# A change to a kernel

A Trainium2 kernel in Tile for eight cores. Each change is traced through the code before it is run; then its result is given, and at the end why.

## The inputs

From the reference program:

~~~python
D_MODEL = 1024
BATCH = 1
SEQ = 1024
DEPTH = 1
CHUNK = 64
D_MIX = D_MODEL
HEAD_DIM = 64
SGU_WIDTH = D_MIX // 4
SGU_HEADS = SGU_WIDTH // HEAD_DIM
SGU_BLOCK = 128
S5_WIDTH = D_MIX // 4
S5_GROUP = 16
S5_N_GROUPS = S5_WIDTH // S5_GROUP
S5_STATE = 64
S5_DT_MIN = 0.001
S5_DT_MAX = 0.1
ATTN_WIDTH = D_MIX // 2
ATTN_HEADS = ATTN_WIDTH // HEAD_DIM
BAND_CHUNKS = 9
BAND = BAND_CHUNKS * CHUNK
MAX_REL = 256
IN_COLS = 2 * SGU_WIDTH + S5_WIDTH + 3 * ATTN_WIDTH
OUT_NORM_GROUP = 64
N_EXPERT_GROUPS = 4
EXPERTS_PER_GROUP = 4
N_EXPERTS = N_EXPERT_GROUPS * EXPERTS_PER_GROUP
TOP_K = 2
D_EXPERT = D_MODEL // 4
EPS = 1e-6
NEG_INF = -1e30
kernel_name = "hybrid_chunk_causal_parallel_heads_hmoe"
~~~

The reference program's inputs, by name, type and shape, before any split over the cores:

~~~text
x: bfloat16 [1, 1024, 1024]
norm_mix: bfloat16 [1, 1024]
w_in: bfloat16 [1, 1024, 2304]
sgu_norm: bfloat16 [1, 256]
sgu_w: bfloat16 [1, 4, 128, 128]
sgu_b: bfloat16 [1, 4, 128]
s5_lambda_re: bfloat16 [1, 16, 64]
s5_lambda_im: bfloat16 [1, 16, 64]
s5_log_dt: bfloat16 [1, 16]
s5_b_re: bfloat16 [1, 16, 64, 16]
s5_b_im: bfloat16 [1, 16, 64, 16]
s5_c_re: bfloat16 [1, 16, 16, 64]
s5_c_im: bfloat16 [1, 16, 16, 64]
s5_d: bfloat16 [1, 256]
s5_glu_w: bfloat16 [1, 256, 256]
s5_glu_b: bfloat16 [1, 256]
q_norm: bfloat16 [1, 64]
k_norm: bfloat16 [1, 64]
rel_bias: bfloat16 [1, 8, 513]
out_norm: bfloat16 [1, 1024]
w_out: bfloat16 [1, 1024, 1024]
norm_ffn: bfloat16 [1, 1024]
router_group_w: bfloat16 [1, 1024, 4]
router_group_b: bfloat16 [1, 4]
router_expert_w: bfloat16 [1, 4, 1024, 4]
router_expert_b: bfloat16 [1, 4, 4]
w_gate: bfloat16 [1, 16, 1024, 256]
w_up: bfloat16 [1, 16, 1024, 256]
w_down: bfloat16 [1, 16, 256, 1024]
~~~

## The kernel

This version passes the check below. Parts that the changes do not touch are left out, as marked.

~~~python
import ml_dtypes
import numpy as np
import concourse.bass as bass
from concourse import mybir
from concourse.libnrt import CoreAddress, get_dma_mask_from_physical, logical_to_physical_core_id
G8 = [list(range(8))]
BF = mybir.dt.bfloat16
F16 = mybir.dt.float16
F32 = mybir.dt.float32
U32 = mybir.dt.uint32
A = mybir.AluOpType
ACT = mybir.ActivationFunctionType
X = mybir.AxisListType.X
EPS = 1e-6
CAP = 64
def input_shard_spec():
    c8 = ("core_a", "core_b", "hbm")
    s = {"rel_bias": (None, c8, None)}
    for k in ("s5_lambda_re", "s5_lambda_im"):
        s[k] = (None, c8, None)
    s["s5_log_dt"] = (None, c8)
    for k in ("s5_b_re", "s5_b_im", "s5_c_re", "s5_c_im"):
        s[k] = (None, c8, None, None)
    s["s5_d"] = (None, c8)
    return s
def _const_table():
    t = np.zeros((128, 1160), np.float32)
    i = np.arange(128)
    t[:, 0:128] = np.eye(128)
    t[:, 128:256] = np.eye(128)[::-1]
    t[:, 256:384] = (i[:, None] <= i[None, :])
    t[:, 384:644] = np.arange(260)[None, :]
    for e in range(4):
        t[e, 644 + 128 * e:644 + 128 * (e + 1)] = 1.0
    return t.astype(ml_dtypes.bfloat16)
def kernel(tc, ins, outs):
    nc = tc.nc
    out = outs[0]
    V, S, T, GP, SP = nc.vector, nc.scalar, nc.tensor, nc.gpsimd, nc.sync
    from contextlib import ExitStack
    with ExitStack() as es:
        E = mybir.EngineType
        es.enter_context(tc.manual_schedule(engines={E.SP, E.PE, E.DVE, E.Activation, E.Pool}))
        pool = es.enter_context(tc.tile_pool(name="sb", bufs=1))
        work = es.enter_context(tc.tile_pool(name="wk", bufs=2))
        psum = es.enter_context(tc.tile_pool(name="ps", bufs=1, space=bass.MemoryType.PSUM))
        def one(shape, dt, name="pone"):
            return psum.tile(shape, dt, name=name, tag="one", bufs=4)
        def big(shape, dt, name="pbig"):
            return psum.tile(shape, dt, name=name, tag="big", bufs=2)
        def sb(shape, dt, name, tag=None):
            return pool.tile(shape, dt, name=name, tag=tag or name)
# ... lines 53 to 64 left out
        GP.dma_start(out=s5p[:, 0:1], in_=ins["s5_lambda_re"][0].rearrange("g p -> (g p)").unsqueeze(1))
        GP.dma_start(out=s5p[:, 1:2], in_=ins["s5_lambda_im"][0].rearrange("g p -> (g p)").unsqueeze(1))
# ... lines 67 to 69 left out
        GP.dma_start(out=crow[:], in_=ct[:, 384:512])
        erow = sb([1, 1024], BF, "erow", "uv")
        GP.dma_start(out=erow[:, 0:384], in_=ins["rel_bias"][0, 0:1, 129:513])
# ... lines 73 to 77 left out
        def bcast_row(eng, name, ap, n):
            t = sb([128, n], BF, name)
            eng.dma_start(out=t[:], in_=ap.partition_broadcast(128))
            return t
# ... lines 82 to 89 left out
        def rsqrt_(ap):
            n = ap.free_size()
            GP.tensor_tensor(out=ap, in0=ap, in1=nhalf[:, 0:n].rearrange("p (a b) -> p a b", a=ap.shape[1])
                             if len(ap.shape) == 3 else nhalf[:, 0:n], op=A.pow)
# ... lines 94 to 113 left out
        edram = nc.dram_tensor("edram", [1, 1024], BF)
        H = sb([128, 640], BF, "H")
        eap = edram[:, :]
        V.tensor_copy(out=erow[:, 384:1024], in_=erow[:, 383:384].broadcast_to([1, 640]))
        GP.dma_start(out=edram[:, :], in_=erow[:])
# ... lines 119 to 153 left out
        def ld(n):
            for _ in range(n):
                if loads:
                    dst, src = loads.pop(0)
                    SP.dma_start(out=dst, in_=src, allow_slow_non_contiguous=True)
# ... lines 159 to 163 left out
        def weight(nm_, e, base):
            return ins[nm_][0, bass.ds(base + e, 1)].rearrange("o (k p) f -> p (o k) f", p=128)
# ... lines 166 to 175 left out
        for e in range(4):
            paced.append((wd[e][:], weight("w_down", e, own)))
        def pace(eng, n=1):
            for _ in range(n):
                if paced:
                    dst, src = paced.pop(0)
                    eng.memset(dst[0:1, 0, 0:1], 0.0)
                    SP.dma_start(out=dst, in_=src)
# ... lines 184 to 188 left out
        PR = sb([128, 2, 9], F32, "PR")
        GP.memset(PR[:, 0, 0:1], 1.0)
        GP.memset(PR[:, 1, 0:1], 0.0)
        SE = sb([128, 2, 8, 2, 16], F32, "SE")
        OE = sb([128, 2, 9, 2, 16], F32, "OE")
        BE = sb([128, 2, 2, 16], F32, "BE")
# ... lines 195 to 199 left out
        TM = sb([128, 2, 4, 32], F32, "TM")
# ... lines 201 to 203 left out
        GP.tensor_tensor(out=xog[:], in0=xoT[:], in1=gT[:, 0:8].unsqueeze(2).broadcast_to([128, 8, 128]), op=A.mult)
        vown, rown = sb([128, 1], F32, "vown"), sb([128, 1], F32, "rown")
        rhalf = sb([128, 1], F32, "rhalf")
        GP.tensor_scalar(out=vown[:], in0=xsf[:, 512:513], scalar1=1.0 / 1024, scalar2=EPS, op0=A.mult, op1=A.add)
        GP.tensor_tensor(out=rown[:], in0=vown[:], in1=nhalf[:, 0:1], op=A.pow)
        GP.tensor_scalar(out=rhalf[:], in0=rown[:], scalar1=0.5, scalar2=None, op0=A.mult)
        vx = sb([128, 8], F32, "vx")
        rstd = sb([128, 8], F32, "rstd")
        GP.tensor_scalar(out=vx[:].unsqueeze(2), in0=xgf[:, :, 512:513], scalar1=1.0 / 1024, scalar2=EPS, op0=A.mult, op1=A.add)
        GP.tensor_tensor(out=rstd[:], in0=vx[:], in1=nhalf[:, 0:8], op=A.pow)
# ... lines 214 to 216 left out
        def c1(j):
            return sc[:, j:j + 1]
        RM = 12582912.0
        P1 = 6.28125
        P2 = float(2 * np.pi - 6.28125)
        LIM = 3.1415925
# ... lines 223 to 256 left out
        def cmul(dre, dim, are, aim, bre, bim, n):
            t = ctmp[:, 0, 0:n]
            u = ctmp[:, 1, 0:n]
            V.tensor_scalar(out=t, in0=aim, scalar1=bim, scalar2=-1.0, op0=A.mult, op1=A.mult)
            V.tensor_scalar(out=u, in0=aim, scalar1=bre, scalar2=None, op0=A.mult)
            V.scalar_tensor_tensor(out=dre, in0=are, scalar=bre, in1=t, op0=A.mult, op1=A.add)
            V.scalar_tensor_tensor(out=dim, in0=are, scalar=bim, in1=u, op0=A.mult, op1=A.add)
# ... lines 264 to 273 left out
        def cexp(dst, pw, n, b, qs=(0, 1)):
            for q in qs:
                p0 = pw[:, q, :].unsqueeze(2).broadcast_to([128, n, 16])
                p1 = pw[:, 1 - q, :].unsqueeze(2).broadcast_to([128, n, 16])
                GP.tensor_tensor(out=t1[:, 0:n, :], in0=p0, in1=b[:, 0, :].unsqueeze(1).broadcast_to([128, n, 16]), op=A.mult)
                GP.tensor_tensor(out=t2[:, 0:n, :], in0=p1, in1=b[:, 1, :].unsqueeze(1).broadcast_to([128, n, 16]), op=A.mult)
                for g in range(2):
                    ps = slice(64 * g, 64 * g + 64)
                    GP.tensor_tensor(out=dst[ps, q, :, g, :], in0=t1[ps, 0:n, :], in1=t2[ps, 0:n, :],
                                     op=A.subtract if q == 0 else A.add)
# ... lines 284 to 286 left out
        def be():
            for g in range(2):
                ps = slice(64 * g, 64 * g + 64)
                GP.tensor_copy(out=BE[ps, 0, g, :], in_=Bb[ps, 0, :])
                GP.tensor_scalar(out=BE[ps, 1, g, :], in0=Bb[ps, 1, :], scalar1=-1.0, scalar2=None, op0=A.mult)
        qk = sb([128, 8, 384], F16, "qk")
        QKT = sb([128, 3, 1024], F16, "QKT")
# ... lines 294 to 296 left out
        def proj(b):
            z = one([128, 2, 224], F32, "z")
            for u in range(2):
                i = 2 * b + u
                for k in range(8):
                    lhsT = xg[:, i, 128 * k:128 * (k + 1)]
                    T.matmul(z[:, u, :], lhsT=lhsT, rhs=whi[:, k, :], start=(k == 0), stop=False)
                    T.matmul(z[:, u, 0:128], lhsT=lhsT, rhs=wlo[:, k, :], start=False, stop=(k == 7))
            z_[b] = z
        def projA(b):
            z = z_[b]
            sq = work.tile([128, 4, 64], F32, name="sq")
            S.activation(out=sq[:].rearrange("p (u h) d -> p u (h d)", u=2), in_=z[:, :, 0:128], func=ACT.Square)
            ss = work.tile([128, 4], F32, name="ss")
            V.tensor_reduce(out=ss[:], in_=sq[:], axis=X, op=A.add)
            ev = work.tile([128, 2], F32, name="ev")
            V.tensor_scalar(out=ev[:], in0=vx[:, 2 * b:2 * b + 2], scalar1=EPS, scalar2=None, op0=A.mult)
            rq = work.tile([128, 2, 2], F32, name="rq")
            V.scalar_tensor_tensor(out=rq[:], in0=ss[:].rearrange("p (u h) -> p u h", h=2), scalar=1.0 / 64,
                                   in1=ev[:].unsqueeze(2).broadcast_to([128, 2, 2]), op0=A.mult, op1=A.add)
            rsqrt_(rq[:])
            for u in range(2):
                i = 2 * b + u
                S.activation(out=zs[:, i, :], in_=z[:, u, 192:224], func=ACT.Copy, scale=rstd[:, i:i + 1])
                SP.dma_start(out=Uc[16 * i:16 * (i + 1), :, :], in_=zs[:, i, :])
                S.activation(out=Vt[:, i, 0:64], in_=z[:, u, 128:192], func=ACT.Copy, scale=rstd[:, i:i + 1])
            rq_[b] = rq
        def projB(b):
            rq = rq_[b]
            qn = work.tile([128, 2, 2, 64], F32, name="qn")
            V.tensor_tensor(out=qn[:], in0=z_[b][:, :, 0:128].rearrange("p u (h d) -> p u h d", d=64),
                            in1=rq[:].unsqueeze(3).broadcast_to([128, 2, 2, 64]), op=A.mult)
            V.tensor_tensor(out=qn[:, :, 0, :], in0=qn[:, :, 0, :], in1=qkg[:].unsqueeze(1).broadcast_to([128, 2, 64]), op=A.mult)
            dst = qk[:, 2 * b:2 * b + 2, :].rearrange("p u (a d) -> p u a d", d=64)
            V.tensor_copy(out=dst[:, :, 0, :], in_=qn[:, :, 0, :])
            V.tensor_copy(out=dst[:, :, 2:4, :], in_=qn[:, :, 1:2, :].broadcast_to([128, 2, 2, 64]))
            V.tensor_tensor(out=dst[:, :, 1, :], in0=qn[:, :, 0, :], in1=dst[:, :, 0, :], op=A.subtract)
            V.tensor_tensor(out=dst[:, :, 4:6, :], in0=qn[:, :, 1:2, :].broadcast_to([128, 2, 2, 64]),
                            in1=dst[:, :, 2:4, :], op=A.subtract)
        def projT(b):
            for u in range(2):
                i = 2 * b + u
                pq = one([128, 3, 128], F16, "pq")
                for a in range(3):
                    T.transpose(pq[:, a, :], qk[:, i, 128 * a:128 * (a + 1)], id16[:])
                S.copy(out=QKT[:, :, 128 * i:128 * (i + 1)], in_=pq[:])
        def oe():
            GP.tensor_scalar(out=OEn[:], in0=OE[:, 1, 1:9, :, :], scalar1=-1.0, scalar2=None, op0=A.mult)
        s5cf = sb([128, 2, 16], F32, "s5cf")
        OEn = sb([128, 8, 2, 16], F32, "OEn")
        CS = sb([128, 2, 128], F32, "CS")
        SN = sb([128, 2, 128], F32, "SN")
        def gen_phasors():
            V.tensor_scalar(out=c1(17), in0=c1(16), scalar1=float(8 / (2 * np.pi)), scalar2=None, op0=A.mult)
            V.tensor_scalar(out=c1(18), in0=c1(17), scalar1=RM, scalar2=None, op0=A.add)
            V.tensor_scalar(out=c1(18), in0=c1(18), scalar1=-RM, scalar2=None, op0=A.add)
            V.tensor_tensor(out=c1(17), in0=c1(17), in1=c1(18), op=A.subtract)
            tu = sb([128, 2, 128], F32, "tu", "Zb")
            tk = sb([128, 2, 128], F32, "tk", "zt")
            V.tensor_scalar(out=tu[:, 0, :], in0=crow[:], scalar1=c1(17), scalar2=0.25, op0=A.mult, op1=A.add)
            V.tensor_scalar(out=tu[:, 1, :], in0=crow[:], scalar1=c1(17), scalar2=None, op0=A.mult)
            V.tensor_scalar(out=tk[:], in0=tu[:], scalar1=RM, scalar2=None, op0=A.add)
            yield
            V.tensor_scalar(out=tk[:], in0=tk[:], scalar1=-RM, scalar2=None, op0=A.add)
            V.tensor_tensor(out=tu[:], in0=tu[:], in1=tk[:], op=A.subtract)
            S.activation(out=CS[:], in_=tu[:], func=ACT.Sin, scale=6.283185)
            V.tensor_copy(out=SN[:, 0, :], in_=CS[:, 1, :])
            V.tensor_scalar(out=SN[:, 1, :], in0=CS[:, 1, :], scalar1=-1.0, scalar2=None, op0=A.mult)
        ST = sb([128, 2, 2, 128], F32, "ST")
        KT = sb([32, 8, 32], F32, "KT")
        s5df = sb([32, 1], F32, "s5df")
        U = sb([128, 2, 128], F32, "U")
        done, sent = [], []
        def s5_st():
            for q in range(2):
                pst = one([128, 2, 128], F32, "pst")
                for hf in range(2):
                    T.transpose(pst[:, hf, :], SE[:, q, 4 * hf:4 * hf + 4, :, :].rearrange("p s g h -> p (s g h)"), idf[:])
                S.copy(out=ST[:, q, :, :], in_=pst[:])
        def gen_s5():
            pu = one([128, 2, 128], F32, "pu")
            for hf in range(2):
# ... lines 379 to 439 left out
            yield from gen_glu()
        def gen_s5w():
            pk = one([32, 8, 32], F32, "pk")
            for q in range(2):
                T.matmul(pk[:].rearrange("p l c -> p (l c)"), lhsT=BE[:, q, :, :].rearrange("p g h -> p (g h)"),
                         rhs=OE[:, q, 0:8, :, :].rearrange("p l g h -> p (l g h)"), start=(q == 0), stop=(q == 1))
            yield
            S.copy(out=KT[:], in_=pk[:])
            yield
            V.scalar_tensor_tensor(out=KT[:, 0, :], in0=idf[0:32, 0:32], scalar=s5df[:], in1=KT[:, 0, :], op0=A.mult, op1=A.add)
            for s_ in range(4):
                ps = slice(32 * s_, 32 * s_ + 32)
                GP.tensor_copy(out=TM[ps, 0, s_:4, :], in_=KT[:, 0:4 - s_, :])
                GP.tensor_copy(out=TM[ps, 1, :, :], in_=KT[:, 4 - s_:8 - s_, :])
            yield 2.4
            done.append(1)
        def oe_(q):
            cexp(OE, PR, 9, s5cf, (q,))
# ... lines 458 to 467 left out
            r_ = sb([128, 4], F32, nm + "r")
            V.tensor_reduce(out=r_[:], in_=sq_[:], axis=X, op=A.add)
            V.tensor_scalar(out=r_[:], in0=r_[:], scalar1=scale * scale / 64, scalar2=EPS, op0=A.mult, op1=A.add)
            rsqrt_(r_[:])
            og = sb([128, 256], F32, nm + "g", "gnsq")
            V.tensor_tensor(out=og[:], in0=src, in1=gain, op=A.mult)
            yield 1.6
            V.scalar_tensor_tensor(out=dst.rearrange("p (g d) -> p g d", d=64), in0=og[:].rearrange("p (g d) -> p g d", d=64),
                                   scalar=scale, in1=r_[:].unsqueeze(2).broadcast_to([128, 4, 64]), op0=A.mult, op1=A.mult)
        uv = sb([128, 512], F32, "uv")
        vst = sb([128, 2], F32, "vst")
        vn = sb([128, 256], F16, "vn")
        wsT = sb([128, 4, 128], BF, "wsT")
        sgb = sb([128, 4], F32, "sgb")
        oa = sb([128, 256], F32, "oa")
        psg_ = []
        def sgu_a():
            psg = one([128, 512], F32, "psg")
            for k in range(8):
                T.matmul(psg[:], lhsT=xog[:, k, :], rhs=wsgu[:, k, :], start=(k == 0), stop=(k == 7))
            psg_.append(psg)
        def gen_sgu_gelu():
            psg = psg_[0]
            S.activation(out=uv[:], in_=psg[:], func=ACT.Copy, scale=rhalf[:])
            tg = sb([128, 512], F32, "tg", "junk")
            S.activation(out=tg[:], in_=psg[:], func=ACT.Square, scale=rown[:])
            yield 1.0
            V.tensor_scalar(out=tg[:], in0=tg[:], scalar1=0.044715, scalar2=1.0, op0=A.mult, op1=A.add)
            V.tensor_tensor(out=tg[:], in0=tg[:], in1=uv[:], op=A.mult)
            yield 1.4
            S.activation(out=tg[:], in_=tg[:], func=ACT.Tanh, scale=2 * 0.7978845608028654)
            yield 1.2
            V.scalar_tensor_tensor(out=uv[:], in0=tg[:], scalar=1.0, in1=uv[:], op0=A.add, op1=A.mult)
            yield 1.2
            gsq = sb([128, 256], F32, "gsq", "gnsq")
            S.activation(out=gsq[:], in_=uv[:, 256:512], func=ACT.Square, accum_out=vst[:, 0:1])
            yield 0.8
            yield from gen_sgu()
        def gen_sgu():
            V.tensor_scalar(out=vst[:, 1:2], in0=vst[:, 0:1], scalar1=1.0 / 256, scalar2=EPS, op0=A.mult, op1=A.add)
            rsqrt_(vst[:, 1:2])
            pws = one([128, 4, 128], BF, "pws")
            for h in range(4):
                T.transpose(pws[:, h, :], sguw[:, h, :], ident)
            yield
            S.copy(out=wsT[:], in_=pws[:])
            GP.memset(wsT[64:128, :, 0:64], 0.0)
            pb = one([128, 4], BF, "pb")
            T.transpose(pb[:], sgub_r[:], ident[0:4, 0:4])
            yield
            V.tensor_copy(out=sgb[:], in_=pb[:])
            V.scalar_tensor_tensor(out=vn[:], in0=uv[:, 256:512], scalar=vst[:, 1:2], in1=sgun[:], op0=A.mult, op1=A.mult)
            yield
            pv = one([128, 256], F32, "pv")
            for h in range(4):
                T.matmul(pv[:, 64 * h:64 * (h + 1)], lhsT=wsT[:, h, :], rhs=vn[:, 64 * h:64 * (h + 1)], start=True, stop=True)
            yield
            for h in range(4):
                V.scalar_tensor_tensor(out=oa[:, 64 * h:64 * (h + 1)], in0=pv[:, 64 * h:64 * (h + 1)], scalar=sgb[:, h:h + 1],
                                       in1=uv[:, 64 * h:64 * (h + 1)], op0=A.add, op1=A.mult)
            yield from gen_norm(oa[:], oall[:, 0:256], onorm[:, 0:256], 1.0, "oa")
            yield
            yield from gen_ot(0)
        oT = sb([128, 8, 128], F16, "oT")
        def gen_ot(c):
            pot = one([128, 2, 128], F16, "pot")
            for k in range(2):
                T.transpose(pot[:, k, :], oall[:, 256 * c + 128 * k:256 * c + 128 * (k + 1)], id16[:])
            yield
            S.copy(out=oT[:, 2 * c:2 * c + 2, :], in_=pot[:])
        wrh = sb([128, 8, 20], BF, "wrh")
        wrl = sb([128, 8, 20], BF, "wrl")
        Ms = sb([128, 20], F32, "Ms")
        Mg = sb([128, 8, 20], F32, "Mg")
        Mh = sb([128, 8, 20], F16, "Mh")
        Ml = sb([128, 8, 20], BF, "Ml")
        folded = []
        def gen_fold():
            wrf = sb([128, 8, 20], F32, "wrf")
            GP.tensor_tensor(out=wrf[:], in0=wr[:], in1=gT[:, 8:16].unsqueeze(2).broadcast_to([128, 8, 20]), op=A.mult)
            GP.tensor_copy(out=wrh[:], in_=wrf[:])
            GP.tensor_tensor(out=wrl[:], in0=wrf[:], in1=wrh[:], op=A.subtract)
            yield
            ptw = one([128, 8, 128], BF, "ptw")
            for k in range(8):
                T.transpose(ptw[:, k, :], wown[:, 128 * k:128 * (k + 1)], ident)
            yield
            wT = sb([128, 8, 128], BF, "wT", "xg")
            S.copy(out=wT[:, 0:4], in_=ptw[:, 0:4])
            yield
            S.copy(out=wT[:, 4:8], in_=ptw[:, 4:8])
            yield
            pm = one([128, 20], F32, "pm")
            for k in range(8):
                T.matmul(pm[:], lhsT=wT[:, k, :], rhs=wrh[:, k, :], start=(k == 0), stop=False)
                T.matmul(pm[:], lhsT=wT[:, k, :], rhs=wrl[:, k, :], start=False, stop=(k == 7))
            yield
            V.tensor_copy(out=Ms[:], in_=pm[:])
            with tc.collective(replica_groups=G8, shared_outs=[Mg[:]], sems=1) as cc:
                inc = cc.remote_dma_broadcast_einops(Mg[:], Ms[:], remote_sem=cc.sems[0], repeat="R p f -> S p R f")
                cc.wait_inc(cc.sems[0], inc, acquire=[Mg[:]])
            folded.append(1)
            yield 6.0
            V.tensor_copy(out=Mh[:], in_=Mg[:])
            V.tensor_tensor(out=Ml[:], in0=Mg[:], in1=Mh[:], op=A.subtract)
        osend = sb([128, 8, 64], F16, "osend")
        po_, pe_, PT_ = {}, {}, {}
        def att_s(i):
            j0 = max(0, i - 4)
            nb = i - j0 + 1
            nk = nb * 128
            ps = big([128, 1024], F32, "psS")
            for c0 in range(0, nk, 512):
                c1_ = min(nk, c0 + 512)
                ks = slice(j0 * 128 + c0, j0 * 128 + c1_)
                T.matmul(ps[:, c0:c1_], lhsT=QKT[:, 0, 128 * i:128 * (i + 1)], rhs=QKT[:, 1, ks], start=True, stop=False)
                T.matmul(ps[:, c0:c1_], lhsT=QKT[:, 0, 128 * i:128 * (i + 1)], rhs=QKT[:, 2, ks], start=False, stop=False)
                for c in range(c0, c1_, 128):
                    b = 4 - (nb - 1) + c // 128
                    T.matmul(ps[:, c:c + 128], lhsT=H[:, 512 - 128 * b:640 - 128 * b], rhs=J, start=False, stop=(c + 128 == c1_))
            nm = work.tile([128, 1], F32, name="nm")
            V.tensor_reduce(out=nm[:], in_=ps[:, 0:nk], axis=X, op=A.max, negate=True)
            pe = work.tile([128, 640], F16, name="pe")
            S.activation(out=pe[:, 0:nk], in_=ps[:, 0:nk], func=ACT.Exp, bias=nm[:])
            pe_[i] = pe
        def att_o(i):
            half, u = divmod(i, 4)
            j0 = max(0, i - 4)
            nb = i - j0 + 1
            ppt = one([128, 5, 128], F16, "ppt")
            for c in range(nb):
                T.transpose(ppt[:, c, :], pe_[i][:, 128 * c:128 * (c + 1)], id16[:])
            PT = work.tile([128, 5, 128], F16, name="PT")
            if i % 2:
                S.copy(out=PT[:, 0:nb, :], in_=ppt[:, 0:nb, :])
            else:
                V.tensor_copy(out=PT[:, 0:nb, :], in_=ppt[:, 0:nb, :])
            PT_[i] = PT
        def att_v(i):
            half, u = divmod(i, 4)
            j0 = max(0, i - 4)
            nb = i - j0 + 1
            PT = PT_[i]
            if u == 0:
                po_[half] = one([128, 4, 65], F32, "po")
            for c in range(nb):
                T.matmul(po_[half][:, u, :], lhsT=PT[:, c, :], rhs=Vt[:, j0 + c, :], start=(c == 0), stop=(c == nb - 1))
        oss = sb([128, 2, 8], F32, "oss")
        of = sb([128, 4, 65], F32, "of")
        osq = sb([128, 4, 64], F32, "osq")
        el = sb([128, 4], F32, "el")
        def at_src(i, n):
            return of[:] if i == 0 else po_[i // 4][:, i % 4:i % 4 + n, :]
        def at_a(i, n):
            po = at_src(i, n)
            ss, ee = oss[:, 0, i:i + n], oss[:, 1, i:i + n]
            if n == 1:
                S.activation(out=osq[:, 3, :], in_=po[:, 0, 0:64], func=ACT.Square, accum_out=ss)
            else:
                S.activation(out=osq[:, 0:n, :], in_=po[:, :, 0:64], func=ACT.Square)
                V.tensor_reduce(out=ss, in_=osq[:, 0:n, :], axis=X, op=A.add)
            V.tensor_copy(out=el[:, 0:n], in_=po[:, :, 64])
            V.scalar_tensor_tensor(out=ee, in0=el[:, 0:n], scalar=EPS, in1=el[:, 0:n], op0=A.mult, op1=A.mult)
        def at_b(i, n):
            ss, ee = oss[:, 0, i:i + n], oss[:, 1, i:i + n]
            V.scalar_tensor_tensor(out=ss, in0=ss, scalar=1.0 / 64, in1=ee, op0=A.mult, op1=A.add)
            rsqrt_(ss)
        def at_c(i, n):
            po = at_src(i, n)
            for u in range(n):
                V.scalar_tensor_tensor(out=osend[:, i + u, :], in0=po[:, u, 0:64], scalar=oss[:, 0, i + u:i + u + 1],
                                       in1=ohead[:], op0=A.mult, op1=A.mult)
        yflat = yrecv[:].rearrange("p r c -> p (r c)")
        def gen_glu():
            pgt = one([128, 2, 128], F32, "pgt")
            for k in range(2):
                T.transpose(pgt[:, k, :], yflat[:, 128 * k:128 * (k + 1)], idf[:])
            yield
            yT = sb([128, 2, 128], F16, "yT")
            V.tensor_copy(out=yT[:], in_=pgt[:])
            yield
            pgl = one([128, 256], F32, "pgl")
            for k in range(2):
                T.matmul(pgl[:], lhsT=yT[:, k, :], rhs=gluw[:, k, :], start=(k == 0), stop=False)
            T.matmul(pgl[:], lhsT=UT[0:1, :], rhs=glub[:], start=False, stop=True)
            yield
            th = sb([128, 256], F32, "th")
            S.activation(out=th[:], in_=pgl[:], func=ACT.Tanh, scale=0.5)
            yield
            ob = sb([128, 256], F32, "ob")
            V.scalar_tensor_tensor(out=ob[:], in0=th[:], scalar=1.0, in1=yflat, op0=A.add, op1=A.mult)
            yield from gen_norm(ob[:], oall[:, 256:512], onorm[:, 256:512], 0.5, "ob")
            yield
            yield from gen_ot(1)
        def keep_warm(dst, n):
            for _ in range(n):
                T.matmul(dst[:], lhsT=ident, rhs=xown[:, 0:512], start=True, stop=True)
        warm = big([128, 512], F32, "warm")
        keep_warm(warm, 16)
        ph_ = gen_phasors()
        ld(4)
        proj(0)
        proj(1)
        be()
        cexp(SE, PRv, 8, Bb, (0,))
        projA(0)
        pace(GP)
        next(ph_)
        proj(2)
        projA(1)
        for _ in ph_:
            pass
        S.activation(out=sc[0:1, 23:24], in_=nhalf[0:1, 0:1], func=ACT.Exp)
        pace(GP)
        cexp(SE, PRv, 8, Bb, (1,))
        GP.tensor_copy(out=s5cf[:], in_=s5c[:])
        oe_(0)
        projB(0)
        projT(0)
        proj(3)
        projA(2)
        GP.memset(H[0:64, 0:64], -1e30)
        GP.memset(H[64:128, 576:640], -1e30)
        lg = sb([128, 24], F32, "lg")
        g8 = sb([128, 8], F32, "g8")
        GP.memset(lg[:, 4:8], -3e38)
        GP.memset(g8[:, 4:8], -3e38)
        oe_(1)
        projB(1)
        projA(3)
        ld(100)
        projT(1)
        oe()
        GP.tensor_copy(out=s5df[:], in_=s5d[:])
        s5, s5w, fold, sg_ = gen_s5(), gen_s5w(), gen_fold(), gen_sgu_gelu()
        pace(GP, 2)
        att_s(0)
        s5_st()
        att_s(1)
        projB(2)
        sgu_a()
        att_o(0)
        att_s(2)
        next(s5)
        next(s5)
        next(sg_)
        projT(2)
        next(s5)
        next(sg_)
        next(sg_)
        next(s5w)
        next(s5w)
        att_o(1)
        next(s5)
        next(s5w)
        next(sg_)
        next(fold)
        pace(GP, 2)
        att_s(3)
        next(s5)
        next(sg_)
        next(fold)
        att_v(0)
        next(fold)
        att_o(2)
        next(s5)
        next(s5w, None)
        next(sg_)
        next(fold)
        att_s(4)
        next(fold)
        next(sg_)
        next(fold)
        next(s5)
        projB(3)
        next(s5)
        pace(GP, 2)
        att_v(1)
        att_o(3)
        next(s5)
        next(s5)
        att_s(5)
        next(s5)
        next(s5)
        next(s5)
        glu = s5
        pace(GP, 2)
        projT(3)
        att_v(2)
        att_o(4)
        next(sg_)
        att_s(6)
        att_v(3)
        V.tensor_copy(out=of[:], in_=po_[0][:])
        next(sg_)
        att_o(5)
        next(sg_)
        att_s(7)
        att_v(4)
        att_o(6)
        next(sg_)
        pace(GP, 2)
        next(glu)
        next(glu)
        att_v(5)
        at_a(0, 4)
        att_o(7)
        at_b(0, 4)
        next(sg_)
        att_v(6)
        att_v(7)
        next(glu)
        at_a(7, 1)
        at_b(7, 1)
        next(glu)
        at_a(4, 3)
        at_b(4, 3)
        at_c(0, 4)
        next(sg_)
        next(glu)
        at_c(7, 1)
        x2p = [big([128, 512], F32, "x2p0"), big([128, 512], F32, "x2p1")]
        def own_part(ks, first=False):
            for n in range(2):
                cs = slice(512 * n, 512 * (n + 1))
                if first:
                    T.matmul(x2p[n][:], lhsT=ident, rhs=xown[:, cs], start=True, stop=False)
                for k in ks:
                    T.matmul(x2p[n][:], lhsT=oT[:, k, :], rhs=wout[:, k, cs], start=False, stop=False)
        orecv = sb([128, 8, 64], F16, "orecv")
        with tc.collective(replica_groups=G8, shared_outs=[orecv[:]], sems=1) as cc:
            at_c(4, 3)
            inc = cc.remote_dma_broadcast_einops(orecv[:], osend[:], remote_sem=cc.sems[0], rearrange="R p S f -> S p R f")
            next(sg_, None)
            next(glu)
            plg = one([128, 20], F32, "plg")
            for k in range(8):
                T.matmul(plg[:], lhsT=xoT[:, k, :], rhs=wrh[:, k, :], start=(k == 0), stop=False)
                T.matmul(plg[:], lhsT=xoT[:, k, :], rhs=wrl[:, k, :], start=False, stop=False)
            own_part((), True)
            warm2 = one([128, 512], F32, "warm2")
            keep_warm(warm2, 5)
            own_part((0, 1))
            keep_warm(warm2, 3)
            for _ in glu:
                pass
            for _ in fold:
                pass
            cc.wait_inc(cc.sems[0], inc, acquire=[orecv[:]])
        pace(GP, 20)
        oflat = orecv[:].rearrange("p r c -> p (r c)")
        pot2 = one([128, 4, 128], F16, "pot2")
        for k in range(4):
            T.transpose(pot2[:, k, :], oflat[:, 128 * k:128 * (k + 1)], id16[:])
        V.tensor_copy(out=oT[:, 4:8, :], in_=pot2[:])
        own_part((2, 3))
        for n in range(2):
            cs = slice(512 * n, 512 * (n + 1))
            for k in range(4, 8):
                T.matmul(x2p[n][:], lhsT=oT[:, k, :], rhs=wout[:, k, cs], start=False, stop=(k == 7))
        for k in range(8):
            T.matmul(plg[:], lhsT=oT[:, k, :], rhs=Mh[:, k, :], start=False, stop=False)
            T.matmul(plg[:], lhsT=oT[:, k, :], rhs=Ml[:, k, :], start=False, stop=(k == 7))
        warm3 = one([128, 512], F32, "warm3")
        keep_warm(warm3, 4)
        late = sb([128, 8192], BF, "late")
        x2 = late[:, 0:2048].bitcast(F32)
        ss2 = sb([128, 4], F32, "ss2")
        for n in range(2):
            cs = slice(512 * n, 512 * (n + 1))
            S.activation(out=x2[:, cs], in_=x2p[n][:], func=ACT.Square, accum_out=ss2[:, n:n + 1])
        V.tensor_tensor(out=ss2[:, 2:3], in0=ss2[:, 0:1], in1=ss2[:, 1:2], op=A.add)
        V.tensor_scalar(out=ss2[:, 3:4], in0=ss2[:, 2:3], scalar1=1.0 / 1024, scalar2=EPS, op0=A.mult, op1=A.add)
        rsqrt_(ss2[:, 3:4])
        r2 = ss2[:, 3:4]
        hb = sb([128, 1024], BF, "hb", "late2")
        for n in range(2):
            cs = slice(512 * n, 512 * (n + 1))
            S.activation(out=hb[:, cs], in_=x2p[n][:], func=ACT.Copy, scale=r2)
        V.scalar_tensor_tensor(out=lg[:, 0:4], in0=plg[:, 0:4], scalar=r2, in1=rb[:, 0:4], op0=A.mult, op1=A.add)
        mx = sb([128, 2, 8], F32, "mx")
        ix = sb([128, 2, 8], U32, "ix")
        ixf = sb([128, 2, 8], F32, "ixf")
        V.max(out=mx[:, 0, :], in_=lg[:, 0:8])
        V.max_index(out=ix[:, 0, :], in_max=mx[:, 0, :], in_values=lg[:, 0:8])
        V.scalar_tensor_tensor(out=lg[:, 8:24], in0=plg[:, 4:20], scalar=r2, in1=rb[:, 4:20], op0=A.mult, op1=A.add)
        V.tensor_copy(out=ixf[:, 0, :], in_=ix[:, 0, :])
        oh = sb([128, 4], BF, "oh")
        V.tensor_scalar(out=oh[:], in0=iota[:, 0:4], scalar1=ixf[:, 0, 0:1], scalar2=None, op0=A.is_equal)
        pc = one([128, 4], F32, "pc")
        T.matmul(pc[:], lhsT=UT, rhs=oh[:], start=True, stop=True)
        sh = sb([128, 2, 256], BF, "sh", "gnsq")
        V.tensor_scalar(out=ixf[:, 1, 0:1], in0=ixf[:, 0, 0:1], scalar1=-64.0, scalar2=None, op0=A.mult)
        V.tensor_scalar(out=sh[:, 0, :], in0=iota1, scalar1=ixf[:, 1, 0:1], scalar2=None, op0=A.add)
        V.scalar_tensor_tensor(out=sh[:, 1, :], in0=sh[:, 0, :], scalar=CAP + 0.5, in1=sh[:, 0, :], op0=A.is_le, op1=A.mult)
        rt = sb([128, 16], F32, "rt")
        sl = sb([128, 4], F32, "sl")
        rank = sb([128, 1], F32, "rank")
        V.scalar_tensor_tensor(out=sl[:], in0=pc[:], scalar=1.0, in1=oh[:], op0=A.mult, op1=A.mult, accum_out=rank[:])
        Pm = sb([128, 256], BF, "Pm")
        V.tensor_scalar(out=Pm[:], in0=sh[:, 1, :], scalar1=rank[:], scalar2=None, op0=A.is_equal)
        V.tensor_scalar(out=rt[:, 0:1], in0=mx[:, 0, 0:1], scalar1=-1.0, scalar2=None, op0=A.mult)
        S.activation(out=rt[:, 8:12], in_=lg[:, 0:4], func=ACT.Exp, bias=rt[:, 0:1], accum_out=rt[:, 1:2])
        et = sb([128, 4, 4], F32, "et")
        V.tensor_tensor(out=et[:], in0=lg[:, 8:24].rearrange("p (g e) -> p e g", e=4),
                        in1=oh[:].unsqueeze(1).broadcast_to([128, 4, 4]), op=A.mult)
        V.tensor_reduce(out=g8[:, 0:4], in_=et[:], axis=X, op=A.add)
        V.max(out=mx[:, 1, :], in_=g8[:])
        V.max_index(out=ix[:, 1, :], in_max=mx[:, 1, :], in_values=g8[:])
        V.tensor_tensor(out=rt[:, 2:3], in0=mx[:, 1, 1:2], in1=mx[:, 1, 0:1], op=A.subtract)
        S.activation(out=rt[:, 3:4], in_=rt[:, 2:3], func=ACT.Exp)
        V.tensor_copy(out=ixf[:, 1, :], in_=ix[:, 1, :])
        hsA = late[:, 4352:5376].rearrange("p (a b c) -> p a b c", a=8, b=4)
        hsB = late[:, 5376:6656].rearrange("p (a b c) -> p a b c", a=8, b=5)
        hrA = late[:, 2048:3072].rearrange("p (a b c) -> p a b c", a=8, b=4)
        hrB = late[:, 3072:4352].rearrange("p (a b c) -> p a b c", a=8, b=5)
        GP.memset(hsB[:, :, 4, :], 0.0)
        def hk(A_, B_, k):
            return A_[:, :, k, :] if k < 4 else B_[:, :, k - 4, :]
        gt = sb([128, 2, 4], F32, "gt")
        gates = sb([128, 4], BF, "gates")
        chain = [
            lambda: (V.scalar_tensor_tensor(out=rt[:, 4:5], in0=rt[:, 3:4], scalar=1.0, in1=rt[:, 1:2], op0=A.add, op1=A.mult),
                     V.reciprocal(out=rt[:, 5:6], in_=rt[:, 4:5])),
            lambda: (V.tensor_tensor(out=rt[:, 6:7], in0=rt[:, 5:6], in1=rt[:, 3:4], op=A.mult),
                     V.tensor_scalar(out=gt[:, 0, :], in0=iota[:, 0:4], scalar1=ixf[:, 1, 0:1], scalar2=rt[:, 5:6],
                                     op0=A.is_equal, op1=A.mult)),
            lambda: (V.tensor_scalar(out=gt[:, 1, :], in0=iota[:, 0:4], scalar1=ixf[:, 1, 1:2], scalar2=rt[:, 6:7],
                                     op0=A.is_equal, op1=A.mult),
                     V.tensor_tensor(out=gates[:], in0=gt[:, 0, :], in1=gt[:, 1, :], op=A.add)),
            lambda: None,
        ]
        keep_warm(warm3, 2)
        with tc.collective(replica_groups=G8, shared_outs=[hrA[:], hrB[:]], sems=2) as cc:
            for d in range(4):
                for u in range(2):
                    k = 2 * d + u
                    ph = one([128, 8, 32], F32, "ph")
                    T.matmul(ph[:].rearrange("p a b -> p (a b)"), lhsT=hb[:, 128 * k:128 * (k + 1)], rhs=Pm[:], start=True, stop=True)
                    if u and k < 7:
                        V.tensor_scalar(out=hk(hsA, hsB, k), in0=ph[:], scalar1=gT[:, 8 + k:9 + k], scalar2=None, op0=A.mult)
                    else:
                        S.activation(out=hk(hsA, hsB, k), in_=ph[:], func=ACT.Copy, scale=gT[:, 8 + k:9 + k])
                if d == 1:
                    inc = cc.remote_dma_broadcast_einops(hrA[:], hsA[:], remote_sem=cc.sems[0], rearrange="R p S d c -> S p R d c")
                chain[d]()
            pgs = one([4, 8, 32], F32, "pgs")
            T.matmul(pgs[:].rearrange("p a b -> p (a b)"), lhsT=gates[:], rhs=Pm[:], start=True, stop=True)
            V.tensor_copy(out=hsB[0:4, :, 4, :], in_=pgs[:])
            inc2 = cc.remote_dma_broadcast_einops(hrB[:], hsB[:], remote_sem=cc.sems[1], rearrange="R p S d c -> S p R d c")
            cc.wait_inc(cc.sems[0], inc, acquire=[hrA[:]])
            cc.wait_inc(cc.sems[1], inc2, acquire=[hrB[:]])
        for n in range(2):
            S.copy(out=x2[:, 512 * n:512 * (n + 1)], in_=x2p[n][:])
        V.tensor_scalar(out=rank[:], in0=rank[:], scalar1=-float(CAP + 1), scalar2=None, op0=A.add)
        pcn = one([1, 4], F32, "pcn")
        T.matmul(pcn[:], lhsT=UT[:, 127:128], rhs=oh[:], start=True, stop=True)
        cn = sb([1, 2, 8], F32, "cn")
        GP.memset(cn[:], -1.0)
        V.tensor_copy(out=cn[:, 0, 0:4], in_=pcn[:])
        V.max(out=cn[:, 1, :], in_=cn[:, 0, :])
        cni = sb([1, 2, 8], U32, "cni")
        V.max_index(out=cni[:, 0, :], in_max=cn[:, 1, :], in_values=cn[:, 0, :])
        V.tensor_copy(out=cni[:, 1, 0:1], in_=cn[:, 1, 0:1])
        def unpermute():
            ppp = one([128, 2, 128], BF, "ppp")
            Pv = Pm[:].rearrange("p (s a c) -> p a s c", a=2, c=16)
            Pr = sb([128, 2, 8, 16], BF, "Pr")
            V.tensor_copy(out=Pr[:], in_=Pv)
            for a in range(2):
                T.transpose(ppp[:, a, :], Pr[:, a].rearrange("p s c -> p (s c)"), ident)
            V.tensor_copy(out=PTm[:], in_=ppp[:])
        PTm = sb([128, 2, 128], BF, "PTm")
        gbc = sb([128, 4, 256], BF, "gbc")
        HT = sb([128, 4, 2, 256], BF, "HT", "qk")
        for e in range(4):
            nb_ = 2 if e == 0 else 1
            pgu = [[one([128, 2 // nb_, 256], F32, "pgu") for _ in range(nb_)] for _ in range(2)]
            def gate_up(w, ks):
                for f in range(2):
                    p_ = pgu[w][f * (nb_ - 1)][:, f * (2 - nb_), :]
                    for k in ks:
                        T.matmul(p_.rearrange("p (a r c) -> p a r c", a=2, c=16), lhsT=(wg, wu)[w][e][:, k, 128 * f:128 * (f + 1)],
                                 rhs=hk(hrA, hrB, k).rearrange("p r (a c) -> p a r c", a=2), start=(k == 0), stop=(k == 7))
            if e == 0:
                for ks in (range(4), range(4, 8)):
                    for w in range(2):
                        gate_up(w, ks)
                unpermute()
                pgb = big([128, 4, 256], F32, "pgb")
                for u in range(4):
                    T.matmul(pgb[:, u, :].rearrange("p (a r c) -> p a r c", a=2, c=16), lhsT=cst[0:4, 644 + 128 * u:772 + 128 * u],
                             rhs=hrB[0:4, :, 4, :].rearrange("p r (a c) -> p a r c", a=2), start=True, stop=True)
                V.tensor_copy(out=gbc[:], in_=pgb[:])
            else:
                gate_up(0, range(8))
                gate_up(1, range(8))
            sg = work.tile([128, 2, 256], BF, name="sg")
            n_ = 2 // nb_
            for b_ in range(nb_):
                S.activation(out=sg[:, b_ * n_:(b_ + 1) * n_], in_=pgu[0][b_][:], func=ACT.Silu)
            V.tensor_tensor(out=sg[:], in0=sg[:], in1=gbc[:, e, :].unsqueeze(1).broadcast_to([128, 2, 256]), op=A.mult)
            for b_ in range(nb_):
                fs = slice(b_ * n_, (b_ + 1) * n_)
                V.tensor_tensor(out=HT[:, e, fs], in0=pgu[1][b_][:], in1=sg[:, fs], op=A.mult)
        ysA = sb([128, 4, 2, 256], BF, "ysA", "QKT")
        ybA = sb([128, 4, 2, 256], BF, "ybA", "whi")
        ys, yb = [ysA[:, q] for q in range(4)], [ybA[:, q] for q in range(4)]
        ev_ = [sb([128, 8, 512], BF, "every0", "xg"), sb([128, 8, 512], BF, "every1", "wsgu")]
        for n in range(2):
            GP.memset(ev_[n][:], 0.0)
        def overflow():
            most = nc.values_load(cni[:, 1, 0:1], engines=(E.SP, E.PE, E.DVE, E.Activation), min_val=0, max_val=128)
            with tc.If(most > CAP):
                gx = nc.values_load(cni[:, 0, 0:1], engines=(E.SP,), min_val=0, max_val=3)
                for e in range(4):
                    SP.dma_start(out=wg[e][:], in_=weight("w_gate", e, gx * 4))
                    SP.dma_start(out=wu[e][:], in_=weight("w_up", e, gx * 4))
                Po = Pm[:, 0:CAP]
                V.tensor_scalar(out=Po, in0=iota[:, 0:CAP], scalar1=rank[:], scalar2=None, op0=A.is_equal)
                ho = late[:, 4352:6656]
                for k in range(8):
                    ph = one([128, CAP], F32, "pho")
                    T.matmul(ph[:], lhsT=hb[:, 128 * k:128 * (k + 1)], rhs=Po, start=True, stop=True)
                    V.tensor_scalar(out=ho[:, CAP * k:CAP * (k + 1)], in0=ph[:], scalar1=gT[:, 8 + k:9 + k], scalar2=None, op0=A.mult)
                pgo = one([4, CAP], F32, "pgo")
                T.matmul(pgo[:], lhsT=gates[:], rhs=Po, start=True, stop=True)
                go = ho[0:4, CAP * 8:CAP * 9]
                V.tensor_copy(out=go, in_=pgo[:])
                pto = one([CAP, 128], BF, "pto")
                T.transpose(pto[:], Po, ident)
                PTo = ho[0:CAP, CAP * 9:CAP * 9 + 128]
                V.tensor_copy(out=PTo, in_=pto[:])
                HTo = late[:, 6656:7168].rearrange("p (e f c) -> p e f c", e=4, f=2)
                for e in range(4):
                    pgb = one([128, CAP], F32, "pgbo")
                    T.matmul(pgb[:], lhsT=cst[0:4, 644 + 128 * e:772 + 128 * e], rhs=go, start=True, stop=True)
                    gv = gbc[:, 0, 0:CAP]
                    V.tensor_copy(out=gv, in_=pgb[:])
                    pgu = []
                    for w in (wg[e], wu[e]):
                        p_ = one([128, 2, CAP], F32, "pguo")
                        for f in range(2):
                            for k in range(8):
                                T.matmul(p_[:, f, :], lhsT=w[:, k, 128 * f:128 * (f + 1)], rhs=ho[:, CAP * k:CAP * (k + 1)],
                                         start=(k == 0), stop=(k == 7))
                        pgu.append(p_)
                    sg = work.tile([128, 2, 256], BF, name="sg")
                    S.activation(out=sg[:, :, 0:CAP], in_=pgu[0][:], func=ACT.Silu)
                    V.tensor_tensor(out=sg[:, :, 0:CAP], in0=sg[:, :, 0:CAP], in1=gv.unsqueeze(1).broadcast_to([128, 2, CAP]), op=A.mult)
                    V.tensor_tensor(out=HTo[:, e], in0=pgu[1][:], in1=sg[:, :, 0:CAP], op=A.mult)
                yo = hb[0:CAP, :]
                wdo = [wg[e][:].rearrange("p k f -> p (k f)").rearrange("p (k f) -> p k f", k=2) for e in range(4)]
                for e in range(4):
                    SP.dma_start(out=wdo[e], in_=weight("w_down", e, gx * 4))
                for n in range(2):
                    cs = slice(512 * n, 512 * (n + 1))
                    yp = one([CAP, 512], F32, "ypo")
                    for e in range(4):
                        for f in range(2):
                            T.matmul(yp[:], lhsT=HTo[:, e, f, :], rhs=wdo[e][:, f, cs], start=(e == 0 and f == 0), stop=(e == 3 and f == 1))
                    S.copy(out=yo[:, cs], in_=yp[:])
                for n in range(2):
                    cs = slice(512 * n, 512 * (n + 1))
                    px_ = one([128, 512], F32, "pxo")
                    T.matmul(px_[:], lhsT=PTo, rhs=yo[:, cs], start=True, stop=True)
                    V.tensor_tensor(out=x2[:, cs], in0=x2[:, cs], in1=px_[:], op=A.add)
        overflow()
        NQ = 4
        W = 1024 // NQ
        def ev(q):
            return ev_[q // 2][:].rearrange("p (j r) f -> p j (r f)", j=2)[:, q % 2].rearrange("p (r f) -> p r f", f=W)
        def down(q, cc):
            cs = slice(W * q, W * (q + 1))
            for a in range(2):
                yp = one([128, W], F32, "yp")
                for e in range(4):
                    for f in range(2):
                        T.matmul(yp[:], lhsT=HT[:, e, f, 128 * a:128 * (a + 1)], rhs=wd[e][:, f, cs],
                                 start=(e == 0 and f == 0), stop=(e == 3 and f == 1))
                if a:
                    S.copy(out=ys[q][:, a, :], in_=yp[:])
                else:
                    V.tensor_copy(out=ys[q][:, a, :], in_=yp[:])
            inc = cc.remote_dma_broadcast_einops(yb[q], ys[q], remote_sem=cc.sems[q],
                                                 rearrange="R (S s) a d -> S (R s) a d", sizes={"s": 16})
            cc.wait_inc(cc.sems[q], inc, acquire=[yb[q]])
        def finish(q, cc):
            pfin = big([128, W], F32, "pfin")
            for a in range(2):
                T.matmul(pfin[:], lhsT=PTm[:, a, :], rhs=yb[q][:, a, :], start=(a == 0), stop=(a == 1))
            e_ = ev(q)
            V.tensor_tensor(out=e_[:, 0, :], in0=pfin[:], in1=x2[:, W * q:W * (q + 1)], op=A.add)
            for arm in tc.SwitchCoreId([E.Pool, E.SP]):
                rank = arm.logical % 8
                phys = [logical_to_physical_core_id(arm.logical - rank + r, arm.node_id_4) for r in range(8)]
                masks = [get_dma_mask_from_physical(phys[r], phys[0]) for r in range(8)]
                sem = cc.sems[NQ + q]
                if rank:
                    to = CoreAddress.from_physical(phys[0])
                    cc.remote_dma(e_[:, rank, :], e_[:, 0, :], remote_sem=sem, pid=to.pnc,
                                  routing_id=to.rid, dma_engine_mask=masks[rank])
                else:
                    if q == 0:
                        cc.wait_entry_barrier(synchronizes=[rest[i] for i in range(NQ)])
                    cc.wait_inc(sem, sum(m.bit_count() for m in masks[1:]), acquire=[rest[q]])
                    SP.dma_start(out=out[0, :, W * q:W * (q + 1)].rearrange("(r p) f -> p r f", p=128), in_=e_)
        rest = [ev(q)[:, 1:8, :] for q in range(NQ)]
        with tc.collective(replica_groups=G8, shared_outs=yb + rest, sems=2 * NQ, alternate_barrier_sems=True) as cc:
            down(0, cc)
            down(1, cc)
            finish(0, cc)
            down(2, cc)
            finish(1, cc)
            down(3, cc)
            finish(2, cc)
            finish(3, cc)
~~~

## The check

Each version is built for the chip and then run in the instruction-level simulator with its race detector on. The run must end, and the outputs must be finite and agree with the reference within bounds. A version can fail by a data race, a semaphore race, a deadlock, NaN or inf, wrong values, a read of memory that it has not written, or a refusal by the build. The simulator fills memory that was never written with NaN and refuses most reads of bytes that still belong to an earlier tile. Tile gives a tile its slot at its first write; tiles of one tag take their slots in the order in which the code first writes them, while other ready work may be reordered; a deadlock over slots is found when the kernel is built.

## Change 1, to the kernel above

~~~diff
--- before.py
+++ after.py
@@ -665,6 +665,9 @@
         warm = big([128, 512], F32, "warm")
         keep_warm(warm, 16)
         ph_ = gen_phasors()
+        s5, s5w, fold, sg_ = gen_s5(), gen_s5w(), gen_fold(), gen_sgu_gelu()
+        lg = sb([128, 24], F32, "lg")
+        g8 = sb([128, 8], F32, "g8")
         ld(4)
         proj(0)
         proj(1)
@@ -680,16 +683,14 @@
         S.activation(out=sc[0:1, 23:24], in_=nhalf[0:1, 0:1], func=ACT.Exp)
         pace(GP)
         cexp(SE, PRv, 8, Bb, (1,))
+        projA(2)
         GP.tensor_copy(out=s5cf[:], in_=s5c[:])
         oe_(0)
         projB(0)
         projT(0)
         proj(3)
-        projA(2)
         GP.memset(H[0:64, 0:64], -1e30)
         GP.memset(H[64:128, 576:640], -1e30)
-        lg = sb([128, 24], F32, "lg")
-        g8 = sb([128, 8], F32, "g8")
         GP.memset(lg[:, 4:8], -3e38)
         GP.memset(g8[:, 4:8], -3e38)
         oe_(1)
@@ -699,7 +700,6 @@
         projT(1)
         oe()
         GP.tensor_copy(out=s5df[:], in_=s5d[:])
-        s5, s5w, fold, sg_ = gen_s5(), gen_s5w(), gen_fold(), gen_sgu_gelu()
         pace(GP, 2)
         att_s(0)
         s5_st()
@@ -1032,7 +1032,6 @@
                     px_ = one([128, 512], F32, "pxo")
                     T.matmul(px_[:], lhsT=PTo, rhs=yo[:, cs], start=True, stop=True)
                     V.tensor_tensor(out=x2[:, cs], in0=x2[:, cs], in1=px_[:], op=A.add)
-        overflow()
         NQ = 4
         W = 1024 // NQ
         def ev(q):
@@ -1076,6 +1075,7 @@
         with tc.collective(replica_groups=G8, shared_outs=yb + rest, sems=2 * NQ, alternate_barrier_sems=True) as cc:
             down(0, cc)
             down(1, cc)
+            overflow()
             finish(0, cc)
             down(2, cc)
             finish(1, cc)
~~~

### Trace

1. Hunks in diff order.
 - Hunk 1 creates the four generators right after `ph_` and calls `sb` for `lg` and `g8` earlier. Names only.
 - Hunk 2 moves `projA(2)` from after `proj(3)` to before `s5cf`, `oe_(0)` and `projB(0)`. It touches `z_[2]`, work tags `sq`, `ss`, `ev`, `rq`, and `zs`, `Uc`, `Vt`. The `lg`/`g8` tile calls leave here; their memsets stay.
 - Hunk 3 removes the old generator creation.
 - Hunks 4 and 5 move `overflow()` from before `NQ = 4` to between `down(1, cc)` and `finish(0, cc)`, inside the last collective. It touches `wg`, `wu`, `Pm`, `late`, `hb`, `gbc`, `sg`, `x2`, and tag `one`.

2. Generators and `lg`/`g8`. Calling a generator function runs no body line; the first `next(s5)` still comes after `att_s(2)`. All four functions are defined above the new line. `lg` and `g8` have tags of their own and get their slot at the first write, `GP.memset(lg[:, 4:8], -3e38)` and `GP.memset(g8[:, 4:8], -3e38)`, which have not moved. These two moves close.

3. `projA(2)`: is its input ready? `proj(2)` stands before `projA(1)`, so `z_[2]` is set and its matmuls are traced. In tag `one` (4 slots), z0, z1 and z2 hold three. `projT(0)` then writes two `pq` tiles: one takes the fourth slot, the next takes that of z0, last read by `projB(0)`. PSUM alone poses no problem here.

4. `projA(2)`: do its work tiles have slots? The pool is `work = es.enter_context(tc.tile_pool(name="wk", bufs=2))`, so two slots per tag.
 - `sq`: written by `S.activation`, read by the `V.tensor_reduce` of the same call. The third tile takes sq0's slot, free after `projA(0)`.
 - `ss` and `ev`: last read by the `V.scalar_tensor_tensor` of the same call. Also free.
 - `rq`: written by that `V.scalar_tensor_tensor`, rescaled by `rsqrt_(rq[:])` on GP, then kept by `rq_[b] = rq`. Its last reader is outside the call: `projB(b)` has `in1=rq[:].unsqueeze(3).broadcast_to([128, 2, 2, 64])` in its first `V.tensor_tensor`.
 So an `rq` tile lives from `projA(b)` to `projB(b)`.

5. Count of live `rq` tiles by hand.
 Before the change: `projA(0)` gives rq0 slot 0; `projA(1)` gives rq1 slot 1; `projB(0)` reads rq0, freeing slot 0; `projA(2)` gives rq2 slot 0; `projB(1)` frees slot 1; `projA(3)` gives rq3 slot 1. Peak 2, which fits exactly.
 After the change: `projA(0)` rq0 slot 0; `projA(1)` rq1 slot 1; `projA(2)` asks for a third slot while rq0 still awaits `projB(0)` and rq1 awaits `projB(1)`. Peak 3 against 2.

6. Can the third request be met by reordering? The first write of rq2 is a V instruction. What would free slot 0 is the first `V.tensor_tensor` of `projB(0)`, also on V and now later in the code. The kernel opens `tc.manual_schedule(engines={E.SP, E.PE, E.DVE, E.Activation, E.Pool})`, which names DVE; read as its name says, the V stream keeps the written order. Then rq2's write waits for rq0's release, that waits for `projB(0)`'s read, and that stands behind rq2's write on the same engine. The only other instruction that would free an `rq` slot here is the first `V.tensor_tensor` of `projB(1)`, later still on V: `rsqrt_` on GP is only another accessor of rq0. The cycle does not depend on timing or data.

7. `overflow()` inside the collective, briefly. Its `rank` is the SBUF tile of the kernel scope; the integer `rank` is local to `finish`. It writes `x2` and every `finish` that reads `x2` follows. It overwrites `wg` and `wu`, but `down(2)` and `down(3)` read `HT` and `wd`, which it leaves alone. `PTm`, read by `finish`, was made by `unpermute()` before `Pm` is overwritten. `ys` and `yb`, with transfers in flight, are not touched. In the conditional block no line waits on another core, so cores taking different branches do not block each other there. Whether the builder accepts `tc.If` within an open collective is not shown by the printed lines; the Trainium skill does not say.

8. Weighing. The only closed failure is the `rq` slot cycle: three tiles must be live where `bufs=2`, with the release behind the request on the DVE stream. It lies early in the kernel and holds on every schedule that keeps V's written order. The remaining doubt is whether the scheduler may let `projB(0)` pass the blocked write. The forecast is a deadlock over slots, found when the kernel is built.

Verdict before the run: it deadlocks (chance of passing: 6 in 100).

### Result

The version deadlocked.

~~~text
concourse.bass_interp.DeadlockException: Deadlock detected!
Tile rq_529 (needed by I-530, InstTensorScalarPtr from kernel.py::315) is waiting for a slot of tag 'rq' (without tag= or offset=, a tile's tag is its name) of pool 'wk' (bufs=2); all of that tag's slots are held by rq_443, rq_502.
If the tiles on a line above must be live at the same time, raise bufs= for their tag or give some of them another tag.
Core 0, ins I-531, InstTensorTensor from kernel.py::92 deadlocked waiting for instruction I-530, InstTensorScalarPtr from kernel.py::315 to complete in instruction I-531
Core 0, ins I-538, InstTensorCopy from kernel.py::687 deadlocked waiting for instruction I-531, InstTensorTensor from kernel.py::92 to start in instruction I-538
Core 0, ins I-539, InstTensorTensor from kernel.py::278 deadlocked waiting for instruction I-538, InstTensorCopy from kernel.py::687 to complete in instruction I-539
Core 0, ins I-540, InstTensorTensor from kernel.py::279 deadlocked waiting for instruction I-538, InstTensorCopy from kernel.py::687 to complete in instruction I-540
Core 0, ins I-540, InstTensorTensor from kernel.py::279 deadlocked waiting for instruction I-539, InstTensorTensor from kernel.py::278 to start in instruction I-540
Core 0, ins I-541, InstTensorTensor from kernel.py::282 deadlocked waiting for instruction I-540, InstTensorTensor from kernel.py::279 to complete in instruction I-541
Core 0, ins I-541, InstTensorTensor from kernel.py::282 deadlocked waiting for instruction I-539, InstTensorTensor from kernel.py::278 to complete in instruction I-541
Core 0, ins I-542, InstTensorTensor from kernel.py::282 deadlocked waiting for instruction I-540, InstTensorTensor from kernel.py::279 to complete in instruction I-542
Core 0, ins I-542, InstTensorTensor from kernel.py::282 deadlocked waiting for instruction I-539, InstTensorTensor from kernel.py::278 to complete in instruction I-542
Core 0, ins I-542, InstTensorTensor from kernels/kernel.p
~~~

## Trying a fix

Steps 4 to 6 found it: line 315 (I-530) is the write of rq2 in the moved `projA(2)`, while rq_443 and rq_502 await `projB(0)` and `projB(1)`. Lines 92 and 687 queue behind it. Three live tiles need `bufs=3`; that keeps the early `projA(2)`.

~~~diff
--- before.py
+++ after.py
@@ -312,5 +312,5 @@
             ev = work.tile([128, 2], F32, name="ev")
             V.tensor_scalar(out=ev[:], in0=vx[:, 2 * b:2 * b + 2], scalar1=EPS, scalar2=None, op0=A.mult)
-            rq = work.tile([128, 2, 2], F32, name="rq")
+            rq = work.tile([128, 2, 2], F32, name="rq", tag="rq", bufs=3)
             V.scalar_tensor_tensor(out=rq[:], in0=ss[:].rearrange("p (u h) -> p u h", h=2), scalar=1.0 / 64,
                                    in1=ev[:].unsqueeze(2).broadcast_to([128, 2, 2]), op0=A.mult, op1=A.add)
~~~

Three slots hold rq0, rq1 and rq2; rq3 comes after `projB(0)` and reuses the first, so the peak is three. Tags `sq`, `ss` and `ev` are free within their own call. The third slot holds 16 bytes of data per partition, so a space failure is unlikely. The main doubt is a fault hidden behind this one: `overflow()` with its `tc.If` inside the open collective, although `tc.SwitchCoreId` already stands there. Chance of passing: 82 in 100.

The patched version passed the check.

The pass confirms that three slots for `rq` suffice and that the check meets no second fault behind the first. The printed output does not show whether the run took the branch of `overflow()`. The patched version was not run on a chip. The patch cures the fault and adds no order. It gives up no part of the change, only a third slot of 16 bytes of data per partition. The code shows no other place to mend, since `sq`, `ss` and `ev` end within their call.

## Why change 1 failed

A tile kept past its call holds its slot until its last reader, so the tiles of a tag live at once may not exceed `bufs` when that reader stands behind the blocked write on an engine in written order, or waits, through other engines too, for work that does. The rule follows from the slot given at first write and from `manual_schedule`, which lists `E.DVE`. Before the change, `projB(0)` stood ahead of `projA(2)` and `projB(1)` ahead of `projA(3)`, which kept the peak at two.

On a chip. The build stops while the instructions are being ordered, so no program exists and nothing reaches a chip.

The trace in hindsight. Steps 4 to 6 decided it, and they hold.

Step 6 read the meaning of `manual_schedule` from its name; the result agrees with that reading for these lines. The patched version keeps `overflow()` between `down(1, cc)` and `finish(0, cc)`, so step 7's doubt about `tc.If` inside an open collective is settled: the builder accepts it and the check passes.

To carry over. When a call that allocates from a rotating pool is moved ahead of the reader of an earlier tile of the same tag, count the tiles live at that point against `bufs`, following those kept past their call, and check whether the reader that frees a slot now stands behind the blocked write on the same engine, or waits, through other engines too, for work behind that write.
